# A change to a kernel

A Trainium2 kernel in raw Bass. Each change is traced through the code before it is run; then its result is given, and at the end why.

## The inputs

From the reference program:

~~~python
D_MODEL = 1024
BATCH = 1
SEQ = 256
DEPTH = 1
N_META = 16
D_MIX = D_MODEL
D_HYENA = D_MIX // 2
D_HGRN = D_MIX - D_HYENA
HYENA_ORDER = 2
SHORT_CONV = 3
FILTER_EMB = 33
FILTER_BANDS = (FILTER_EMB - 1) // 2
FILTER_HIDDEN = 64
DECAY_TARGET = 1e-2
FAST_DECAY_PCT = 0.3
SLOW_DECAY_PCT = 1.5
HGRN_HEAD_DIM = 128
HGRN_HEADS = D_HGRN // HGRN_HEAD_DIM
CHUNK = 64
N_GROUPS = 8
EXPERTS_PER_GROUP = 8
N_EXPERTS = N_GROUPS * EXPERTS_PER_GROUP
TOP_K = 2
D_EXPERT = D_MODEL // 2
MOE_BLOCK = 128
D_HYENA_PROJ = (HYENA_ORDER + 1) * D_HYENA
D_HGRN_PROJ = 5 * D_HGRN
D_IN_PROJ = D_HYENA_PROJ + D_HGRN_PROJ
EPS = 1e-6
DEPTH_2 = 2
N_MEM = 256
N_BRANCH = 5
BRANCH_WIDTH = D_MODEL // 2
N_HEADS = 4
HEAD_DIM = BRANCH_WIDTH // N_HEADS
SB_BLOCK = 128
GMLP_BLOCK = 128
GM_GROUPS = 4
CONV_WIDTH = 4
ROPE_BASE = 10000.0
_first_inputs = second_inputs
_narrow_inputs = second_inputs
_drawn_inputs = setup_inputs
def setup_inputs(seed=0):
    out = dict(first_inputs(seed))
    for name, value in second_inputs(seed + 1).items():
        if name != "x":
            out[name + "_2"] = value
    return out
def setup_inputs(seed=0):
    import zlib
    import numpy as np
    out = dict(_drawn_inputs(seed))
    spreads = {}
    factors = {'lb_bwd': 4.615,
     'b_fgate_2': 26.088,
     'hgrn_norm': 3.975,
     'filt_freq': 3.375,
     'hyena_norm': 2.772,
     'norm_ffn': 3.011}
    for name, (base, spread) in spreads.items():
        noise = np.random.default_rng([zlib.crc32(name.encode()), seed]).standard_normal(out[name].shape)
        drawn = base * np.exp(spread * noise) if base else spread * noise
        out[name] = jnp.asarray(drawn.astype(out[name].dtype))
    for name, factor in factors.items():
        out[name] = (out[name] * factor).astype(out[name].dtype)
    return out
~~~

## The kernel

This version passes the check below. Parts that the changes do not touch are left out, as marked.

~~~python
import math
from contextlib import ExitStack
import numpy as np
import concourse.bass as bass
from concourse import mybir
F32 = mybir.dt.float32
I32 = mybir.dt.int32
ALU = mybir.AluOpType
ACT = mybir.ActivationFunctionType
AX = mybir.AxisListType.X
P = 128
D = 1024
KD = D // P
SEQ = 256
META = 16
T = META + SEQ
HALF = D // 2
# ... lines 18 to 25 left out
NE, NG, EPG = 64, 8, 8
CAP = 32
GRP = 4
NGRP = NE // GRP
FE = HALF
LAYERS = 2
NH, HD = 4, 128
NC2 = SEQ // CH
NBR = 5
FG = 32
EPS = 1e-6
MAGIC = 12582912.0
TWO_PI_HI = 6.28125
TWO_PI_LO = 2 * math.pi - 6.28125
BIG = 1e30
SCALE = HD ** -0.5
WSLOT = 4096
# ... lines 43 to 48 stand in the diff
               ("ml_v",), ("ml_o",), ("ml_z",), ("rt_q", "rt_k"), ("rt_v",), ("gm_v",), ("rt_z", "gm_u"), ("gm_z",)]
ON_TOKENS = ("mem_v", "sb_v", "ml_v", "rt_v", "gm_v")
MERGE_ORDER = (4, 0, 1, 3, 2)
SHARED_W = 28300
class Pack:
    def __init__(self):
        self.parts, self.at, self.n = [], {}, 0
    def add(self, name, a):
        a = np.asarray(a, np.float32)
        full = np.zeros((P, a.shape[1]), np.float32)
        full[: a.shape[0]] = a
        self.at[name] = (self.n, a.shape[1])
        self.parts.append(full)
        self.n += a.shape[1]
    def array(self):
        return np.ascontiguousarray(np.concatenate(self.parts, axis=1))
def tiles_of(a):
# ... lines 66 to 68 left out
def shape_constants():
    c = Pack()
    i = np.arange(P)
    c.add("ident", np.eye(P))
    c.add("ones", np.ones((P, P)))
# ... lines 74 to 84 left out
    half = HD // 2
    inv = (np.float32(10000.0) ** (-(np.arange(half, dtype=np.float32) / np.float32(half)))).astype(np.float32)
# ... lines 87 to 92 left out
    c.add("slots", np.broadcast_to(np.arange(CAP)[None], (P, CAP)))
    c.add("eight", np.broadcast_to(np.arange(8)[None], (P, 8)))
    c.add("eps", np.full((P, 1), EPS))
# ... lines 96 to 99 left out
    earlier = np.zeros((P, SEQ))
# ... lines 101 to 104 left out
    for at, kt, qs in ((0, 0, np.arange(SEQ)), (SEQ, 1, np.arange(P, SEQ))):
# ... lines 106 to 132 left out
def cols(v):
    v = np.asarray(v)
    return v.reshape(-1, P).T
def first_params(a):
    c = Pack()
    c.add("norm_mix", cols(a["norm_mix"]))
    c.add("norm_ffn", cols(a["norm_ffn"]))
    c.add("norm_final", cols(a["norm_final"]))
    c.add("conv_w", cols(a["conv_w"]))
    c.add("conv_b", cols(a["conv_b"]))
    c.add("skip", cols(a["filt_skip"]))
    c.add("hyena_norm", cols(a["hyena_norm"]))
    c.add("lb", np.concatenate([cols(a["lb_fwd"]), cols(a["lb_bwd"])], axis=1))
    c.add("hgrn_norm", cols(a["hgrn_norm"]))
# ... lines 147 to 150 left out
def layer_params(a, l):
    c = Pack()
    c.add("norm_pre", cols(a["norm_pre_2"][l]))
    c.add("norm_post", cols(a["norm_post_2"][l]))
    c.add("mem_norm", cols(a["mem_norm_2"][l]))
    c.add("conv_q", cols(a["conv_q_2"][l]))
    c.add("conv_k", cols(a["conv_k_2"][l]))
# ... lines 158 to 160 left out
class Chain:
    def __init__(self, eng, sem):
        self.eng, self.sem, self.base, self.n = eng, sem, 0, 0
# ... lines 164 to 171 left out
    def end_turn(self, per):
        assert self.n == per, (self.sem, self.n)
class Layout:
    def __init__(self, arena, at=0):
        self.arena, self.at = arena, at
    def take(self, *dims):
        n = int(np.prod(dims))
        v = self.arena[:, self.at:self.at + n]
        self.at += n
        if len(dims) == 2:
            v = v.rearrange("p (a b) -> p a b", b=dims[1])
        elif len(dims) == 3:
            v = v.rearrange("p (a b c) -> p a b c", b=dims[1], c=dims[2])
        return v
def norm_squares(act, src, squares, done):
    act.activation(squares, src, ACT.Square).then_inc(done, 1)
def norm_sum(pe, ones, squares, n, out, done):
    for k in range(n):
        last = pe.matmul(out, ones, squares[:, k, :], start=(k == 0), stop=(k == n - 1))
    last.then_inc(done, 1)
def norm_rstd(act, chain, out, total, width, eps, done):
    chain.link(act.activation(out, total, ACT.Ln, bias=eps, scale=1.0 / width))
    act.activation(out, out, ACT.Exp, scale=-0.5).then_inc(done, 1)
def build_program(nc, d, spot):
    with ExitStack() as ctx:
        named = {}
        def sem(name):
            if name not in named:
                named[name] = nc.alloc_semaphore(name)
            return named[name]
        ring = ctx.enter_context(nc.sbuf_tensor("ring", [P, RING, WSLOT], F32))
        arena = ctx.enter_context(nc.sbuf_tensor("arena", [P, SHARED_W], F32))
        rounds = ctx.enter_context(nc.sbuf_tensor("rounds", [P, 2], I32))
        pos_i = ctx.enter_context(nc.sbuf_tensor("pos_i", [P, SEQ], I32))
        ps = ctx.enter_context(nc.psum_tensor("ps", [P, 8, 512], F32))
        lay = Layout(arena)
# ... lines 208 to 224 left out
        ident, ones, eps = C("ident"), C("ones"), C("eps")
        m1 = Layout(arena, free_at)
# ... lines 227 to 230 left out
        assert m1.at <= SHARED_W, m1.at
        scratch = ring[:, RING1:RING, :].rearrange("p a b -> p (a b)")
# ... lines 233 to 236 left out
        assert m2.at <= 2 * WSLOT
# ... lines 238 to 248 left out
        assert m3.at <= HG * TP
        JOB_AT, STEP_OF, JOB_ENDS, at = {}, {}, [], 0
# ... lines 251 to 257 left out
        MERGE_AT = at
        for _ in range(PAIRS // 2):
            at += 4
            JOB_ENDS.append(at)
        OUT_AT = at
        for _ in range(2):
            at += 4
            JOB_ENDS.append(at)
        JOBS = at
        NU = len(JOB_ENDS)
        assert JOBS % 2 == 0 and NU % RING2 == 0
        def job(name, i):
            return JOB_AT[name] + i * STEP_OF[name]
        ly = Layout(arena, free_at)
        w_if = ly.take(KD, FG + 4)
        y_all = ly.take(NBR, 4, SEQ)
# ... lines 274 to 279 stand in the diff
        xa_s = ly.take(8, 4)
        gm_st, gm_mv, gm_x = ly.take(2, 8), ly.take(2, 2), ly.take(2, P)
        rt_q, rt_k, rt_v = ly.take(4, SEQ), ly.take(4, SEQ), ly.take(2, HALF)
        r_mem = ly.at
        mem_t = ly.take(KD, SEQ)
        ml_qk = arena[:, r_mem:r_mem + 8 * SEQ]
# ... lines 286 to 294 stand in the diff
        gm_u, gm_v = la.take(4, SEQ), la.take(2, HALF)
        assert ly.at <= SHARED_W, (ly.at, SHARED_W)
        spare = ring[:, RING2:RING, :].rearrange("p a b -> p (a b)")
        lw = Layout(spare)
        sb_q, sb_k, sb_v = lw.take(4, SEQ), lw.take(4, SEQ), lw.take(2, HALF)
        sb_z, sb_sp, sb_w = lw.take(2, 3 * P), lw.take(3 * P), lw.take(3 * P)
        keyneg = lw.take(3 * P)
        r_three = lw.at
        lw = Layout(spare)
        wide = lw.take(8, SEQ + 4)
        wide_flat = spare[:, 0:8 * SEQ]
        ml_v = lw.take(2, HALF)
        ml_o = lw.take(4, SEQ)
        assert lw.at <= r_three
        lw = Layout(spare)
        hn_sq, hn_r = lw.take(4, SEQ), lw.take(4, SEQ)
# ... lines 311 to 319 left out
        assert lw.at <= (RING - RING2) * WSLOT
# ... lines 321 to 327 left out
        assert lw.at <= (RING - RING2) * WSLOT
# ... lines 329 to 333 left out
        def P2(l, name, i=0, rows=P, row=0):
            at, w = spot["layer"][name]
            return param2[row:row + rows, bass.ds(l * w_param2 + at + i, 1)]
# ... lines 337 to 348 left out
        def layers_sync(sp):
            with sp.Fori(0, LAYERS) as l:
                w2 = d["w_layers"]
                for u in range(NU):
                    s = u % RING2
                    before = JOB_ENDS[u - RING2] if u >= RING2 else JOB_ENDS[NU - RING2 + u] - JOBS
                    job_done(sp, l, before - 1)
                    width = 3072 if len(UNIT_AT) <= u < len(UNIT_AT) + PAIRS // 2 else WSLOT
                    sp.dma_start(ring[:, s, 0:width], w2[bass.ds(l * NU + u, 1), :, 0:width].rearrange("a p n -> (a p) n")).then_inc(sem(f"w3_in{s}"), 16)
            out = d["out"].rearrange("(k p) t -> p k t", p=P)
            for k in range(0, KD, 2):
                sp.wait_ge(sem("x_out"), LAYERS * KD + k + 2)
                sp.dma_start(out[:, k:k + 2, :], x_tok[:, k:k + 2, :]).then_inc(sem("out"), 16)
            sp.wait_ge(sem("out"), 16 * KD // 2)
        def layers_pe(pe):
            pe.sem_inc(sem("job"), JOBS)
            pe.sem_inc(sem("job_out0"), JOBS // 2)
            pe.sem_inc(sem("job_out1"), JOBS // 2)
            pe.sem_inc(sem("x_out"), KD)
            with pe.Fori(0, LAYERS) as l:
# ... lines 369 to 372 left out
                def strip(name, s, lhs=an):
# ... lines 374 to 376 left out
                    t = ring[:, u % RING2, :].rearrange("p (s k m) -> p s k m", s=4, k=KD)
# ... lines 378 to 384 left out
                def on_tokens(name, m, lhs=an):
# ... lines 386 to 388 left out
                    t = ring[:, u % RING2, :].rearrange("p (s k m) -> p s k m", s=4, k=KD)
# ... lines 390 to 394 left out
                def project(name, lhs=an):
                    for i in range(2 if name in ON_TOKENS else 4):
                        (on_tokens if name in ON_TOKENS else strip)(name, i, lhs)
                for k in range(KD):
                    w("sq_pre", KD, k + 1)
                    last = pe.matmul(ps[:, 3, 0:SEQ], ones, an[:, k, :], start=(k == 0), stop=(k == KD - 1))
# ... lines 401 to 419 left out
                for hd in range(NH):
# ... lines 421 to 426 left out
                    pe.matmul(bank[:, P:SEQ], ones, sb_sp[:, SEQ:3 * P], start=False, stop=True, skip_group_check=True).then_inc(sem("sr_ps"), 1)
# ... lines 428 to 445 left out
                for hd in range(NH):
# ... lines 447 to 452 left out
                    for st in range(2):
                        for mt in range(2):
                            last = pe.transpose(ps[:, 4 + hd % 2, mt * SEQ + st * P:mt * SEQ + (st + 1) * P],
                                                xa_l[:, hd % 2, st, mt * P:(mt + 1) * P], ident)
# ... lines 457 to 467 left out
                for k in range(KD):
                    last = pe.matmul(ps[0:FG + 4, 2, 0:SEQ], w_if[:, k, :], an[:, k, :], start=(k == 0), stop=(k == KD - 1))
# ... lines 470 to 473 left out
                for tt in range(2):
                    last = pe.matmul(ps[:, 3, 4 * tt:4 * tt + 4], ml_g[0:4, 0, tt * P:(tt + 1) * P], ident[0:4, 0:4], start=True, stop=True)
# ... lines 476 to 494 left out
                for hd in range(NH):
# ... lines 496 to 502 left out
                    causal_sum(ps[:, 4 + hd % 2, SEQ:2 * SEQ], lambda kt: ones, ml_w[:, hd % 2, :]).then_inc(sem("mo_ps"), 1)
# ... lines 504 to 515 left out
                for i, src in enumerate((rt_q, rt_q, rt_k, rt_k)):
                    pe.matmul(ps[:, 2 + i, :], C("rot"), xr(src[:, 2 * (i % 2):2 * (i % 2) + 2, :]), start=True, stop=True).then_inc(sem("rr_ps"), 1)
# ... lines 518 to 547 left out
                for p in range(PAIRS):
# ... lines 549 to 552 left out
                    t = ring[:, u % RING2, (p % 2) * 1536:(p % 2 + 1) * 1536].rearrange("p (k m) -> p k m", m=P)
                    j = MERGE_AT + 2 * p
                    evacuated(pe, l, j - 2)
                    for k in range(KD):
                        last = pe.matmul(ps[:, j % 2, 0:SEQ], t[:, k, :], an[:, k, :], start=(k == 0), stop=(k == KD - 1))
# ... lines 558 to 565 left out
                for i in range(KD + 1):
                    if i < KD:
# ... lines 568 to 570 left out
                        t = ring[:, u % RING2, :].rearrange("p (s k m) -> p s k m", s=4, k=KD)
# ... lines 572 to 578 left out
                    if i >= 1:
                        w("post_sq", KD, i)
                        last = pe.matmul(ps[:, 2, 0:SEQ], ones, post_sq[:, i - 1, :], start=(i == 1), stop=(i == KD))
                last.then_inc(sem("ss_post"), 1)
        def layers_act(act):
# ... lines 584 to 586 left out
            with act.Fori(0, LAYERS) as l:
# ... lines 588 to 591 left out
                def take(name, i, dst, scale=None):
                    j = job(name, i)
                    job_done(act, l, j)
                    src = ps[:, j % 2, :] if name in ON_TOKENS else ps[:, j % 2, 0:SEQ]
                    ins = act.mul(dst, src, scale) if scale else act.copy(dst, src)
                    ins.then_inc(sem(f"job_out{j % 2}"), 1)
# ... lines 598 to 601 left out
                for k in range(KD):
                    w("x_out", KD, k + 1)
                    act.activation(an[:, k, :], x_tok[:, k, :], ACT.Square).then_inc(sem("sq_pre"), 1)
                for dst, name in ((w_if, "w_if"), (gm_ws, "gm_ws")):
                    act.dma_start(xr(dst), d[name][bass.ds(l, 1)].rearrange("a p n -> (a p) n")).then_inc(sem("in_layer"), 16)
                act.dma_start(late, d["late"]).then_inc(sem("in_layer"), 16)
                act.dma_start(xr(gm_rows), d["gm_rows"][bass.ds(l, 1), :].rearrange("a n -> (a n)").partition_broadcast(P)).then_inc(sem("in_rows"), 16)
                w("ss_pre", 1, 1)
                norm_rstd(act, lc, rstd[:, 0:SEQ], ps[:, 3, 0:SEQ], D, eps, sem("pre_r"))
# ... lines 611 to 616 left out
                def sb_softplus(hd):
# ... lines 618 to 624 left out
                    act.activation(sb_sp, sb_sp, ACT.Ln, bias=ones[:, 0:1]).then_inc(sem("sb_ln"), 1)
# ... lines 626 to 657 left out
                link(act.activation(wide_flat, wide_flat, ACT.Ln, bias=ones[:, 0:1]))
# ... lines 659 to 662 left out
                act.activation(ml_g[0:4, 2, :], ml_g[0:4, 2, :], ACT.Ln, bias=ones[0:4, 0:1]).then_inc(sem("mg_l"), 1)
# ... lines 664 to 689 left out
                def head_rstd(tag, at):
                    w(f"{tag}_var", 1, 1)
                    link(act.activation(xr(hn_r), ps[:, at:at + 2, :].rearrange("p a b -> p (a b)"), ACT.Ln, bias=eps))
# ... lines 693 to 711 left out
                link(act.activation(gm_mv[:, :, 1], gm_mv[:, :, 1], ACT.Ln, bias=eps))
# ... lines 713 to 730 left out
                norm_rstd(act, lc, rstd[:, 0:SEQ], ps[:, 2, 0:SEQ], D, eps, sem("post_r"))
                lc.end_turn(per)
        def layers_dve(dve):
            vc = Chain(dve, sem("dve_layer_chain"))
            link, tick = vc.link, vc.tick
            link(dve.tensor_scalar(mean_of, ones, 1.0 / P, None, ALU.mult))
            start, per = vc.n, DVE_LINKS
            with dve.Fori(0, LAYERS) as l:
# ... lines 739 to 752 left out
                for k in range(KD):
                    dve.scalar_tensor_tensor(an[:, k, :], x_tok[:, k, :], P2(l, "norm_pre", k), rstd[:, 0:SEQ], ALU.mult, ALU.mult).then_inc(sem("pre_n"), 1)
                link(dve.tensor_scalar(keyneg, C("keymask"), BIG, -BIG, ALU.mult, ALU.add))
                for k in range(KD):
                    dve.scalar_tensor_tensor(mem_t[:, k, :], mem_raw[:, k, :], P2(l, "mem_norm", k), hn_mem, ALU.mult, ALU.mult).then_inc(sem("mem_n"), 1)
# ... lines 758 to 868 left out
                def head_scale(src, tag, y, done):
                    w(f"{tag}_r", 1, 1)
                    link(dve.tensor_tensor(xr(src), xr(src), xr(hn_r), ALU.mult))
                    dve.tensor_tensor(xr(y), xr(y), xr(src), ALU.mult).then_inc(sem(done), 1)
                w("ml_h", NH, NH)
                head_scale(ml_q, "mlh", y_all[:, 1], "ml_y")
                for i, src in enumerate((rt_q, rt_q, rt_k, rt_k)):
                    s = src[:, 2 * (i % 2):2 * (i % 2) + 2, :]
# ... lines 877 to 949 left out
        assert m1.at <= SHARED_W, m1.at
# ... lines 951 to 954 left out
        assert m4.at <= 3 * 4 * HALF
        m5 = Layout(ring[:, RING1 - 2:RING1, :].rearrange("p a b -> p (a b)"))
# ... lines 957 to 959 left out
        assert m5.at <= 2 * WSLOT
# ... lines 961 to 963 left out
        decay = m6.take(2, NCH)
        head_sq, hyena_sq = a[:, 0:4, :], a[:, 4:8, :]
        assert m6.at <= 2 * WSLOT
        e1 = Layout(arena, free_at)
        xn = e1.take(2, D)
        router = e1.take(KD, NG + NE)
        logits = e1.take(2, NG + NE)
        pick = e1.take(2, NE)
        slot_of = e1.take(2, NE)
        chosen = e1.take(2, NE)
        small = e1.take(24, 16)
        onehot = e1.take(2, P)
        weighted = e1.take(2, P)
        xg = e1.take(KD, P)
        back = e1.take(SEQ)
        gate_e = e1.take(FE)
# ... lines 980 to 986 stand in the diff
            return v.rearrange("p a b -> p (a b)")
        block_one = ExitStack()
        block = block_one.enter_context(nc.Block())
        def job_evacuated(eng, j):
            eng.wait_ge(sem(f"strip_out{j % 2}"), j // 2 + 1)
        def strip_at(j):
            return ps[:, j % 2, 0:T]
        @block.sync
        def _(sp):
            sp.dma_start(const, d["const"]).then_inc(sem("in_const"), 16)
            sp.dma_start(param1, d["param1"]).then_inc(sem("in_param1"), 16)
            for l in range(LAYERS):
                sp.dma_start(param2[:, l * w_param2:(l + 1) * w_param2], d["param2"][l]).then_inc(sem("in_param2"), 16)
            sp.dma_start(pos_i[:, :], d["positions"].partition_broadcast(P)).then_inc(sem("in_pos"), 16)
            sp.dma_start(feat[0:33, 0:T], d["features"][0:33, 0:T]).then_inc(sem("in_feat"), 16)
            sp.dma_start(fw1[0:33, :], d["filt_w1"]).then_inc(sem("in_feat"), 16)
            sp.dma_start(fw2[0:64, :], d["filt_w2"]).then_inc(sem("in_feat"), 16)
            sp.dma_start(xr(h), d["h"]).then_inc(sem("in_h"), 16)
            sp.dma_start(fw3[0:64, :, :], d["filt_w3"].rearrange("k (a b) -> k a b", b=HALF)).then_inc(sem("in_w3"), 16)
            sp.dma_start(xr(window), d["features"][:, T:T + 3 * HALF]).then_inc(sem("in_w3"), 16)
            sp.dma_start(four.rearrange("p a b c -> p (a b c)"), d["fourier"]).then_inc(sem("in_four"), 16)
            for u in range(10):
# ... lines 1009 to 1027 stand in the diff
            def strip(j, unit, s, rhs, n):
                if j % 4 == 0:
                    pe.wait_ge(sem(f"w1_in{unit % RING1}"), 16 * (unit // RING1 + 1))
                if j >= 2:
                    job_evacuated(pe, j - 2)
                w = ring[:, unit % RING1, :].rearrange("p (s k m) -> p s k m", s=4, k=KD)
                for k in range(KD):
                    last = pe.matmul(ps[:, j % 2, 0:n], w[:, s, k, :], rhs(k), start=(k == 0), stop=(k == KD - 1))
                last.then_inc(sem("strip"), 1)
            pe.wait_ge(sem("in_feat"), 48)
            pe.matmul(ps[0:64, 2, 0:T], fw1[0:33, :], zT[0:33, :], start=True, stop=True).then_inc(sem("hid"), 1)
            pe.wait_ge(sem("sq_mix"), 1)
            pe.wait_ge(sem("in_const"), 16)
            norm_sum(pe, ones, a, KD, ps[:, 3, 0:T], sem("ss_mix"))
            pe.wait_ge(sem("hid_act"), 1)
            pe.matmul(ps[0:64, 2, 0:T], fw2[0:64, :], hid[0:64, :], start=True, stop=True).then_inc(sem("hid"), 1)
            pe.wait_ge(sem("hid_act"), 2)
            pe.wait_ge(sem("in_w3"), 32)
            n = 0
            for tt in range(3):
                for c in range(4):
                    if n >= 4:
                        pe.wait_ge(sem("filt"), n - 3)
                    pe.matmul(ps[0:TW[tt], 4 + n % 4, :], hid[0:64, tt * P:tt * P + TW[tt]], fw3[0:64, c, :],
# ... lines 1052 to 1059 left out
            for o in range(2):
                for part, basis in ((0, cosm), (1, sinm)):
                    for ft in range(3):
# ... lines 1063 to 1066 left out
                        for tt in range(3):
                            last = pe.matmul(ps[0:TW[ft], 4 + n % 4, :], basis[0:TW[tt], tt, ft * P:ft * P + TW[ft]],
                                             filt[0:TW[tt], tt, 2 * part + o, :], start=(tt == 0), stop=(tt == 2))
# ... lines 1070 to 1073 left out
            def conv_stage(n):
                o, k = n // 8, n % 8
                if k == 0:
# ... lines 1077 to 1079 left out
                    for tt in range(3):
                        if tt == 2:
                            pe.wait_ge(sem("zt"), 3 * o + 1)
                        for c in range(4):
                            last = pe.transpose(ps[0:TW[tt], 2 + tt % 2, c * P:(c + 1) * P], conv[:, c, tt * P:tt * P + TW[tt]], ident)
                        last.then_inc(sem("zt_ps"), 1)
                elif k < 4:
# ... lines 1087 to 1090 left out
                    for part, basis in ((0, cosm), (1, sinm)):
                        for tt in range(3):
                            last = pe.matmul(ps[0:TW[ft], 4 + part, :], basis[0:TW[tt], tt, ft * P:ft * P + TW[ft]],
                                             zt[0:TW[tt], tt, :], start=(tt == 0), stop=(tt == 2))
# ... lines 1095 to 1105 left out
            for c in range(NCH):
# ... lines 1107 to 1112 left out
                for hd in range(NH):
                    last = pe.transpose(ps[0:CH, 6 + c % 2, hd * P:(hd + 1) * P], hg[:, 12 + hd, c * CH:(c + 1) * CH], ident)
# ... lines 1115 to 1117 left out
            def head_sum(hd):
                pe.wait_ge(sem("sq_head"), hd + 1)
                pe.matmul(ps[:, HEAD_BANKS[hd], 0:T], ones, head_sq[:, hd, :], start=True, stop=True).then_inc(sem("ss_head"), 1)
            job_evacuated(pe, HY + HG - 2)
            job_evacuated(pe, HY + HG - 1)
            for it in range(2 * NH):
# ... lines 1124 to 1136 left out
                for i in range(NCH - 1):
                    c = i + bwd
                    last = pe.transpose(ps[0:CH, 7, i * P:(i + 1) * P], f_kd[:, b, c * CH:(c + 1) * CH], ident)
# ... lines 1140 to 1157 left out
                    last = pe.matmul(ps[:, out, c * CH:(c + 1) * CH], vt[0:CH, c, hd * P:(hd + 1) * P],
                                     sc_m[0:CH, b, c * CH:(c + 1) * CH], start=(c == 0 and not bwd), stop=False, skip_group_check=True)
                    if c != (NCH - 1 if bwd else 0):
                        i = c if bwd else c - 1
                        last = pe.matmul(ps[:, out, c * CH:(c + 1) * CH], states[:, b, i * P:(i + 1) * P],
                                         f_qe[:, b, c * CH:(c + 1) * CH], start=False, stop=False, skip_group_check=True)
                last.then_inc(sem("scan_ps"), 1)
                if 3 * it + 5 < 16:
                    conv_stage(3 * it + 5)
                if it == 6:
                    pe.wait_ge(sem("sq_hy"), 1)
                    norm_sum(pe, ones, hyena_sq, 4, ps[:, 4, 0:T], sem("ss_hy"))
                    head_sum(0)
                    head_sum(1)
                if it == 7:
                    head_sum(2)
# ... lines 1174 to 1180 stand in the diff
            pe.sem_inc(sem("unit_free"), 2)
            norm_sum(pe, ones, a[:, :, 0:SEQ], KD, ps[:, 2, 0:SEQ], sem("ss_ffn"))
            pe.wait_ge(sem("normed_ffn"), KD)
            pe.wait_ge(sem("in_router"), 16)
            for tt in range(2):
                for k in range(KD):
                    last = pe.matmul(ps[:, 7, tt * (NG + NE):(tt + 1) * (NG + NE)], a[:, k, tt * P:(tt + 1) * P], router[:, k, :],
                                     start=(k == 0), stop=(k == KD - 1))
            last.then_inc(sem("logits_ps"), 1)
            n = 0
            for tt in range(2):
                for k in range(KD):
                    if n >= 4:
                        pe.wait_ge(sem("xn"), n - 3)
                    pe.transpose(ps[:, 3 + n % 4, 0:P], a[:, k, tt * P:(tt + 1) * P], ident).then_inc(sem("xn_ps"), 1)
                    n += 1
            pe.wait_ge(sem("chosen"), 1)
            pe.matmul(ps[:, 7, 0:NE], C("before"), chosen[:, 0, :], start=True, stop=True)
            pe.matmul(ps[:, 7, NE:2 * NE], ones, chosen[:, 0, :], start=True, stop=False)
# ... lines 1200 to 1250 stand in the diff
        def _(act):
            ac = Chain(act, sem("act_chain"))
            act.preload_act_table_set(LN_EXP)
            act.wait_ge(sem("in_h"), 16)
            norm_squares(act, xr(h), xr(a), sem("sq_mix"))
            act.wait_ge(sem("in_const"), 16)
            act.wait_ge(sem("ss_mix"), 1)
            norm_rstd(act, ac, rstd, ps[:, 3, 0:T], D, eps, sem("rstd_mix"))
            for i in range(2):
                act.wait_ge(sem("hid_arg"), i + 1)
                act.activation(hid[0:64, :], hid[0:64, :], ACT.Sin).then_inc(sem("hid_act"), 1)
            for j in range(HY + HG):
                if j == 4:
                    for n in range(12):
                        o, part, ft = n // 6, n // 3 % 2, n % 3
                        act.wait_ge(sem("spectrum_ps"), n + 1)
# ... lines 1267 to 1290 left out
            def head_rstd(hd):
                act.wait_ge(sem("ss_head"), hd + 1)
                norm_rstd(act, ac, head_sq[:, hd, :], ps[:, HEAD_BANKS[hd], 0:T], P, eps, sem("rstd_head"))
            for step in range(2 * NH + 1):
# ... lines 1295 to 1303 left out
                if step == 8:
                    act.wait_ge(sem("ss_hy"), 1)
                    norm_rstd(act, ac, rstd, ps[:, 4, 0:T], HALF, eps, sem("rstd_hy"))
# ... lines 1307 to 1319 left out
                    act.wait_ge(sem("z"), 12)
                    act.activation(hyena_sq, conv[:, 0:4, :], ACT.Square).then_inc(sem("sq_hy"), 1)
            head_squares(NH - 1)
            head_rstd(NH - 2)
            head_rstd(NH - 1)
            act.wait_ge(sem("strip_out0"), 20)
            act.wait_ge(sem("strip_out1"), 20)
            act.dma_start(xr(router), d["router"]).then_inc(sem("in_router"), 16)
            act.dma_start(xr(mem_raw), d["mem"]).then_inc(sem("in_mem"), 16)
            norm_squares(act, x_tok, an, sem("sq_ffn"))
            act.wait_ge(sem("ss_ffn"), 1)
            norm_rstd(act, ac, rstd[:, 0:SEQ], ps[:, 2, 0:SEQ], D, eps, sem("rstd_ffn"))
            for n in range(2 * KD):
                act.wait_ge(sem("xn_ps"), n + 1)
                act.copy(xn[:, n // KD, (n % KD) * P:(n % KD + 1) * P], ps[:, 3 + n % 4, 0:P]).then_inc(sem("xn"), 1)
            act.wait_ge(sem("route_arg"), 1)
# ... lines 1336 to 1342 stand in the diff
                with act.Fori(0, NGRP) as g:
# ... lines 1344 to 1357 stand in the diff
        def _(dve):
            vc = Chain(dve, sem("dve_chain"))
            link, tick = vc.link, vc.tick
            dve.memset(padded[:, :, 0:1], 0.0)
            dve.memset(padded[:, :, T + 1:T + 2], 0.0).then_inc(sem("edges"), 1)
            dve.wait_ge(sem("in_param1"), 16)
            for i in range(2):
                dve.wait_ge(sem("hid"), i + 1)
                ph, wr = hid[0:64, :], wrap[0:64, :]
                link(dve.tensor_scalar(ph, ps[0:64, 2, 0:T], P1(f"filt_b{i + 1}", rows=64), P1("filt_freq", rows=64), ALU.add, ALU.mult))
                link(dve.tensor_scalar(wr, ph, 0.5 / math.pi, MAGIC, ALU.mult, ALU.add))
                link(dve.tensor_scalar(wr, wr, -MAGIC, None, ALU.add))
                link(dve.scalar_tensor_tensor(ph, wr, -TWO_PI_HI, ph, ALU.mult, ALU.add))
                link(dve.scalar_tensor_tensor(ph, wr, -TWO_PI_LO, ph, ALU.mult, ALU.add))
                dve.tensor_scalar(ph, ph, math.pi * (1 - 1e-7), -math.pi * (1 - 1e-7), ALU.min, ALU.max).then_inc(sem("hid_arg"), 1)
                if i == 0:
# ... lines 1374 to 1379 left out
            for tt in range(3):
                for c in range(4):
                    dve.wait_ge(sem("filt_ps"), n + 1)
                    dve.tensor_tensor(filt[0:TW[tt], tt, c, :], ps[0:TW[tt], 4 + n % 4, :], window[0:TW[tt], tt, :], ALU.mult).then_inc(sem("filt"), 1)
# ... lines 1384 to 1416 left out
            for j in range(HY + HG):
                if j < HY:
                    job_evacuated(dve, j)
                    src = padded[:, j % 4, :]
                    y = conv[:, j, :]
                    link(dve.tensor_scalar(y, src[:, 0:T], P1("conv_w", j), P1("conv_b", j), ALU.mult, ALU.add))
                    link(dve.scalar_tensor_tensor(y, src[:, 1:T + 1], P1("conv_w", HY + j), y, ALU.mult, ALU.add))
                    dve.scalar_tensor_tensor(y, src[:, 2:T + 2], P1("conv_w", 2 * HY + j), y, ALU.mult, ALU.add).then_inc(sem("convolved"), 1)
# ... lines 1425 to 1438 left out
            def conv_stage(n):
                o, k = n // 8, n % 8
                if k == 0:
                    for tt in range(3):
                        dve.wait_ge(sem("zt_ps"), 3 * o + tt + 1)
                        dve.tensor_copy(zt[0:TW[tt], tt, :], ps[0:TW[tt], 2 + tt % 2, :]).then_inc(sem("zt"), 1)
# ... lines 1445 to 1548 left out
            for k in range(KD):
                dve.scalar_tensor_tensor(an[:, k, :], x_tok[:, k, :], P1("norm_ffn", k), rstd[:, 0:SEQ], ALU.mult, ALU.mult).then_inc(sem("normed_ffn"), 1)
# ... lines 1551 to 1564 left out
            dve.wait_ge(sem("logits_ps"), 1)
# ... lines 1566 to 1571 left out
            for tt in range(2):
                (link if tt else tick)(dve.tensor_reduce(e_sel[:, tt, :], pick[:, tt, :].rearrange("p (g e) -> p e g", g=NG), AX, ALU.add))
# ... lines 1574 to 1577 left out
            def spread(out, per_expert):
                for tt in range(2):
                    ins = dve.tensor_tensor(out[:, tt, :].rearrange("p (g e) -> p g e", g=NG), g_hot[:, tt, :].unsqueeze(2).to_broadcast([P, NG, EPG]),
                                            per_expert[:, tt, :].unsqueeze(1).to_broadcast([P, NG, EPG]), ALU.mult)
                    (link if tt else tick)(ins)
# ... lines 1583 to 1599 left out
            link(dve.tensor_scalar(first[:, 0, :], first[:, 0, :], 1.0 / CAP, 0.5 - 0.5 / CAP, ALU.mult, ALU.add))
# ... lines 1601 to 1603 left out
            n_rounds = dve.value_load(rounds[0:1, 0:1], min_val=1, max_val=SEQ // CAP)
            mc = Chain(dve, sem("expert_chain"))
            per = 4
            slots = C("slots").unsqueeze(1).to_broadcast([P, GRP, CAP])
            with dve.Fori(0, n_rounds) as r:
                with dve.Fori(0, NGRP) as g:
                    it = dve.snap(r * NGRP + g)
                    mc.turn(it, per, 0)
                    for tt in range(2):
                        mc.tick(dve.tensor_tensor(onehot[:, tt, :].rearrange("p (e s) -> p e s", e=GRP), slots,
                                                  slot_of[:, tt, bass.ds(g * GRP, GRP)].unsqueeze(2).to_broadcast([P, GRP, CAP]), ALU.is_equal))
                    dve.wait_ge(mc.sem, mc.base + mc.n)
                    for tt in range(2):
                        ins = dve.tensor_tensor(weighted[:, tt, :].rearrange("p (e s) -> p e s", e=GRP), onehot[:, tt, :].rearrange("p (e s) -> p e s", e=GRP),
                                                pick[:, tt, bass.ds(g * GRP, GRP)].unsqueeze(2).to_broadcast([P, GRP, CAP]), ALU.mult)
                    ins.then_inc(sem("onehot"), 1)
                    dve.wait_ge(sem("gather_ps"), it + 1)
                    for j in range(2):
                        dve.tensor_copy(xr(xg[:, 4 * j:4 * j + 4, :]), ps[:, 4 + j, :]).then_inc(sem("xg"), 1)
                    dve.wait_ge(sem("gate_exp"), it + 1)
                    mc.link(dve.tensor_scalar(gate_e, gate_e, 1.0, None, ALU.add))
# ... lines 1625 to 1633 stand in the diff
                    dve.wait_ge(sem("scatter_ps"), it + 1)
                    for k in range(0, KD, 2):
                        dve.tensor_tensor(x_tok[:, k:k + 2, :], x_tok[:, k:k + 2, :], ps[:, 4 + k // 2, :].rearrange("p (k t) -> p k t", k=2),
                                          ALU.add).then_inc(sem("scattered"), 1)
                    dve.wait_ge(sem("scattered"), it * 4 + 4)
                    mc.end_turn(per)
                dve.tensor_scalar(xr(slot_of), xr(slot_of), -float(CAP), None, ALU.add).then_inc(sem("round_end"), 1)
                dve.wait_ge(sem("round_end"), r + 1)
            dve.nop().then_inc(sem("experts_done"), 1)
            dve.wait_ge(sem("ss_final"), 1)
            dve.wait_ge(sem("rstd_final"), 1)
            for k in range(KD):
                dve.scalar_tensor_tensor(x_tok[:, k, :], x_tok[:, k, :], P1("norm_final", k), rstd[:, 0:SEQ], ALU.mult, ALU.mult).then_inc(sem("x_final"), 1)
        block_one.close()
        nc.clear_and_free_semaphores(list(named.values()))
        named.clear()
        nc.all_engine_barrier()
        with nc.Block() as block:
            @block.sync
            def _(sp):
                layers_sync(sp)
# ... lines 1655 to 1663 left out
INPUTS = ["const", "fourier", "features", "param1", "filt_w1", "filt_w2", "filt_w3", "h", "w_first", "router",
          "w_experts", "positions", "mem", "w_layers", "param2", "late", "w_if", "gm_ws", "gm_rows"]
# ... lines 1666 to 1669 left out
def units(s):
    return s.reshape(-1, 4, P, KD * P).transpose(0, 2, 1, 3).reshape(-1, P, WSLOT)
def expert_units(gate, up, down):
    out = np.empty((NGRP, 12, P, WSLOT), np.float32)
    for i, w in enumerate((gate, up)):
        out[:, 4 * i:4 * i + 4] = np.asarray(w).reshape(NGRP, GRP, 4, 2, P, FE).transpose(0, 2, 4, 3, 1, 5).reshape(NGRP, 4, P, WSLOT)
    out[:, 8:] = np.asarray(down).reshape(NGRP, GRP, 4, P, D).transpose(0, 2, 3, 1, 4).reshape(NGRP, 4, P, WSLOT)
    return out.reshape(NGRP * 12, P, WSLOT)
def layout(a):
# ... lines 1679 to 1686 left out
    router = np.concatenate([a["w_router_group"][0], a["w_router_expert"][0].reshape(D, NE)], axis=1)
    out["router"] = router.reshape(KD, P, NG + NE).transpose(1, 0, 2).reshape(P, -1)
    out["w_experts"] = expert_units(a["w_gate"][0], a["w_up"][0], a["w_down"][0])
# ... lines 1690 to 1703 left out
    for l in range(LAYERS):
# ... lines 1705 to 1714 left out
        pair = np.concatenate([gate, up], axis=3)[list(MERGE_ORDER)].transpose(1, 0, 2, 3).reshape(-1, 2, P, 1536).transpose(0, 2, 1, 3).reshape(-1, P, 3072)
        parts.append(np.concatenate([pair, np.zeros((len(pair), P, WSLOT - 3072), np.float32)], axis=2))
# ... lines 1717 to 1721 left out
    w_if = np.zeros((LAYERS, D, FG + 4), np.float32)
# ... lines 1723 to 1727 left out
def kernel(**inputs):
# ... lines 1729 to 1737 left out
    d["out"] = nc.dram_tensor("out", (D, SEQ), F32, kind="ExternalOutput").ap()
    build_program(nc, d, spot)
    r = run_bass_kernel_spmd(nc, [send], core_ids=[0])
    return r.results[0]["out"].T.reshape(1, SEQ, D)
~~~

## The check

Each version is built for the chip and then run in the instruction-level simulator with its race detector on. The run must end, and the outputs must be finite and agree with the reference within bounds. A version can fail by a data race, a semaphore race, a deadlock, NaN or inf, wrong values, a read of memory that it has not written, or a refusal by the build. The simulator fills memory that was never written with NaN and refuses most reads of bytes that still belong to an earlier tile.

## Change 1, to the kernel above

~~~diff
--- before.py
+++ after.py
@@ -43,6 +43,8 @@
 LN_EXP = "natural_log_exp_and_others"
 RING = 6
 RING1 = 4
+DEEP = 8
+DEEP_SLOTS = (2, 3, 4, 5, 6, 7, 0, 1)
 HEAD_BANKS = (2, 3, 5, 7)
 RING2 = 3
 UNIT_GROUPS = [("sb_q",), ("sb_k",), ("sb_v",), ("sb_z",), ("mem_k", "xa_q"), ("mem_v",), ("xa_z",), ("ml_q", "ml_k"),
@@ -274,6 +276,9 @@
         esig = ly.take(2, SEQ)
         gm_ws = ly.take(4, P)
         gm_rows = ly.take(3, HALF)
+        ly_mem_at = ly.at
+        mem_raw, hn_mem = ly.take(KD, SEQ), ly.take(SEQ)
+        ly_mem_end = ly.at
         mean_of = ly.take(P)
         n_lc = sum(w for _, w in spot["late"].values())
         late = ly.take(n_lc)
@@ -286,9 +291,7 @@
         la = Layout(arena, r_mem)
         ml_q, ml_k = la.take(4, SEQ), la.take(4, SEQ)
         r_two = ly.at
-        mem_sq = ly.take(KD, SEQ)
-        mem_raw = ly.take(KD, SEQ)
-        hn_mem = ly.take(SEQ)
+        ly.take(KD, SEQ)
         la = Layout(arena, r_two)
         xa_l, xa_t = la.take(2, 2, SEQ), la.take(2, 2, SEQ)
         la = Layout(arena, r_two)
@@ -980,7 +983,11 @@
         mid = e1.take(FE)
         mid_t = e1.take(FE // P, P)
         y_slot = e1.take(D)
-        assert e1.at <= SHARED_W
+        more_at = SHARED_W - (DEEP - RING) * WSLOT
+        assert e1.at <= ly_mem_at and ly_mem_end <= more_at, (e1.at, ly_mem_at, ly_mem_end, more_at)
+        def deep_slot(n):
+            q = DEEP_SLOTS[n % DEEP]
+            return ring[:, q, :] if q < RING else arena[:, more_at + (q - RING) * WSLOT:more_at + (q - RING + 1) * WSLOT]
         x_tok = h[:, :, META:T]
         an = a[:, :, 0:SEQ]
         def xr(v):
@@ -1009,19 +1016,18 @@
                 if u >= RING1:
                     sp.wait_ge(sem("strip"), 4 * (u - RING1 + 1))
                 sp.dma_start(ring[:, u % RING1, :], d["w_first"][u]).then_inc(sem(f"w1_in{u % RING1}"), 16)
-            def expert_unit(v, g, free):
-                s = (v + 2) % RING
-                sp.wait_ge(sem("unit_free"), free + v + 1)
-                src = d["w_experts"][bass.ds(g * 12 + v, 1), :, :].rearrange("a p n -> (a p) n")
-                sp.dma_start(ring[:, s, :], src).then_inc(sem(f"w2_in{s}"), 16)
-            for v in range(12):
-                expert_unit(v, 0, 0)
+            def expert_unit(n, g, free):
+                sp.wait_ge(sem("unit_free"), free + n + 1)
+                src = d["w_experts"][bass.ds(g * 24 + n, 1), :, :].rearrange("a p n -> (a p) n")
+                sp.dma_start(deep_slot(n), src).then_inc(sem(f"w2_in{n % DEEP}"), 16)
+            for n in range(24):
+                expert_unit(n, 0, 0)
             sp.wait_ge(sem("rounds"), 1)
             n_rounds = sp.value_load(rounds[0:1, 0:1], min_val=1, max_val=SEQ // CAP)
-            with sp.Fori(1, n_rounds * NGRP) as it:
-                g = sp.snap(it % NGRP)
-                for v in range(12):
-                    expert_unit(v, g, it * 12)
+            with sp.Fori(1, n_rounds * (NGRP // 2)) as it:
+                g = sp.snap(it % (NGRP // 2))
+                for n in range(24):
+                    expert_unit(n, g, it * 24)
             sp.wait_ge(sem("in_param2"), 16 * LAYERS)
         @block.tensor
         def _(pe):
@@ -1174,7 +1180,7 @@
             head_sum(NH - 1)
             pe.wait_ge(sem("mixed_hg"), NH)
             pe.wait_ge(sem("mixed_hy"), NH)
-            pe.sem_inc(sem("unit_free"), 4)
+            pe.sem_inc(sem("unit_free"), DEEP - 2)
             for j in range(HY + HG, HY + HG + KD):
                 strip(j, j // 4, j % 4, lambda k: conv[:, k, META:T] if k < 4 else hg[:, k - 4, TP - SEQ:TP], SEQ)
             pe.wait_ge(sem("sq_ffn"), 1)
@@ -1200,51 +1206,53 @@
             pe.matmul(ps[:, 7, NE:2 * NE], C("before"), chosen[:, 1, :], start=False, stop=True)
             pe.matmul(ps[:, 7, 2 * NE:3 * NE], ones, chosen[:, 0, :], start=True, stop=False)
             pe.matmul(ps[:, 7, 2 * NE:3 * NE], ones, chosen[:, 1, :], start=False, stop=True).then_inc(sem("slots_ps"), 1)
+            pe.wait_ge(sem("sq_mem"), 1)
+            norm_sum(pe, ones, an, KD, ps[:, 2, 0:SEQ], sem("ss_mem"))
             pe.wait_ge(sem("rounds"), 1)
             n_rounds = pe.value_load(rounds[0:1, 0:1], min_val=1, max_val=SEQ // CAP)
             with pe.Fori(0, n_rounds) as r:
-                with pe.Fori(0, NGRP) as g:
-                    it = pe.snap(r * NGRP + g)
-                    pe.wait_ge(sem("onehot"), it + 1)
-                    for k in range(KD):
+                with pe.Fori(0, NGRP // 2) as g:
+                    pair = pe.snap(r * (NGRP // 2) + g)
+                    for half in range(2):
+                        it = pe.snap(pair * 2 + half)
+                        pe.wait_ge(sem("onehot"), it + 1)
+                        for k in range(KD):
+                            for tt in range(2):
+                                last = pe.matmul(ps[:, 4 + k // 4, (k % 4) * P:(k % 4 + 1) * P], xn[:, tt, k * P:(k + 1) * P],
+                                                 onehot[:, tt, :], start=(tt == 0), stop=(tt == 1))
+                        last.then_inc(sem("gather_ps"), 1)
                         for tt in range(2):
-                            last = pe.matmul(ps[:, 4 + k // 4, (k % 4) * P:(k % 4 + 1) * P], xn[:, tt, k * P:(k + 1) * P],
-                                             onehot[:, tt, :], start=(tt == 0), stop=(tt == 1))
-                    last.then_inc(sem("gather_ps"), 1)
-                    for tt in range(2):
-                        last = pe.transpose(ps[:, 7, tt * P:(tt + 1) * P], weighted[:, tt, :], ident)
-                    last.then_inc(sem("back_ps"), 1)
-                    pe.wait_ge(sem("xg"), 2 * it + 2)
-                    for v in range(8):
-                        s = (v + 2) % RING
-                        pe.wait_ge(sem(f"w2_in{s}"), it * 32 + (v // RING + 1) * 16)
-                        w = ring[:, s, :].rearrange("p (k e n) -> p k e n", k=2, n=FE)
-                        for k in range(2):
-                            for e in range(GRP):
-                                last = pe.matmul(ps[CAP * e:CAP * (e + 1), v // 4, :], xg[:, (v % 4) * 2 + k, CAP * e:CAP * (e + 1)],
-                                                 w[:, k, e, :], start=(v % 4 == 0 and k == 0), stop=(v % 4 == 3 and k == 1))
-                        last.then_inc(sem("unit_free"), 1)
-                    pe.wait_ge(sem("mid"), it + 1)
-                    for c in range(FE // P):
-                        last = pe.transpose(ps[:, 6, c * P:(c + 1) * P], mid[:, c * P:(c + 1) * P], ident)
-                    last.then_inc(sem("mid_ps"), 1)
-                    pe.wait_ge(sem("mid_t"), it + 1)
-                    for v in range(8, 12):
-                        s = (v + 2) % RING
-                        pe.wait_ge(sem(f"w2_in{s}"), it * 32 + (v // RING + 1) * 16)
-                        w = ring[:, s, :].rearrange("p (e n) -> p e n", n=D)
-                        for half in range(2):
-                            for e in range(GRP):
-                                last = pe.matmul(ps[CAP * e:CAP * (e + 1), 2 + half, :], mid_t[:, v - 8, CAP * e:CAP * (e + 1)],
-                                                 w[:, e, half * 512:(half + 1) * 512], start=(v == 8), stop=(v == 11))
-                        last.then_inc(sem("unit_free"), 1)
-                    pe.wait_ge(sem("y_slot"), 2 * it + 2)
-                    for k in range(KD):
-                        last = pe.matmul(ps[:, 4 + k // 2, (k % 2) * SEQ:(k % 2 + 1) * SEQ], y_slot[:, k * P:(k + 1) * P], back,
-                                         start=True, stop=True)
-                    last.then_inc(sem("scatter_ps"), 1)
-            pe.wait_ge(sem("sq_mem"), 1)
-            norm_sum(pe, ones, mem_sq, KD, ps[:, 1, 0:SEQ], sem("ss_mem"))
+                            last = pe.transpose(ps[:, 7, tt * P:(tt + 1) * P], weighted[:, tt, :], ident)
+                        last.then_inc(sem("back_ps"), 1)
+                        pe.wait_ge(sem("xg"), 2 * it + 2)
+                        for v in range(8):
+                            n = half * 12 + v
+                            pe.wait_ge(sem(f"w2_in{n % DEEP}"), pair * 48 + (n // DEEP + 1) * 16)
+                            w = deep_slot(n).rearrange("p (k e n) -> p k e n", k=2, n=FE)
+                            for k in range(2):
+                                for e in range(GRP):
+                                    last = pe.matmul(ps[CAP * e:CAP * (e + 1), v // 4, :], xg[:, (v % 4) * 2 + k, CAP * e:CAP * (e + 1)],
+                                                     w[:, k, e, :], start=(v % 4 == 0 and k == 0), stop=(v % 4 == 3 and k == 1))
+                            last.then_inc(sem("unit_free"), 1)
+                        pe.wait_ge(sem("mid"), it + 1)
+                        for c in range(FE // P):
+                            last = pe.transpose(ps[:, 6, c * P:(c + 1) * P], mid[:, c * P:(c + 1) * P], ident)
+                        last.then_inc(sem("mid_ps"), 1)
+                        pe.wait_ge(sem("mid_t"), it + 1)
+                        for v in range(8, 12):
+                            n = half * 12 + v
+                            pe.wait_ge(sem(f"w2_in{n % DEEP}"), pair * 48 + (n // DEEP + 1) * 16)
+                            w = deep_slot(n).rearrange("p (e n) -> p e n", n=D)
+                            for cols in range(2):
+                                for e in range(GRP):
+                                    last = pe.matmul(ps[CAP * e:CAP * (e + 1), 2 + cols, :], mid_t[:, v - 8, CAP * e:CAP * (e + 1)],
+                                                     w[:, e, cols * 512:(cols + 1) * 512], start=(v == 8), stop=(v == 11))
+                            last.then_inc(sem("unit_free"), 1)
+                        pe.wait_ge(sem("y_slot"), 2 * it + 2)
+                        for k in range(KD):
+                            last = pe.matmul(ps[:, 4 + k // 2, (k % 2) * SEQ:(k % 2 + 1) * SEQ], y_slot[:, k * P:(k + 1) * P], back,
+                                             start=True, stop=True)
+                        last.then_inc(sem("scatter_ps"), 1)
             pe.wait_ge(sem("sq_final"), 1)
             norm_sum(pe, ones, an, KD, ps[:, 0, 0:SEQ], sem("ss_final"))
         @block.scalar
@@ -1336,7 +1344,10 @@
             act.activation(small[:, 4:6, 0:8], small[:, 4:6, 0:8], ACT.Exp).then_inc(sem("route_exp"), 1)
             act.activation(small[:, 14:16, 0:1], small[:, 14:16, 0:1], ACT.Exp).then_inc(sem("route_exp"), 1)
             act.wait_ge(sem("in_mem"), 16)
-            norm_squares(act, mem_raw, mem_sq, sem("sq_mem"))
+            act.wait_ge(sem("logits_ps"), 1)
+            norm_squares(act, mem_raw, an, sem("sq_mem"))
+            act.wait_ge(sem("ss_mem"), 1)
+            norm_rstd(act, ac, hn_mem, ps[:, 2, 0:SEQ], D, eps, sem("rstd_mem"))
             act.wait_ge(sem("rounds"), 1)
             n_rounds = act.value_load(rounds[0:1, 0:1], min_val=1, max_val=SEQ // CAP)
             with act.Fori(0, n_rounds) as r:
@@ -1344,14 +1355,12 @@
                     it = act.snap(r * NGRP + g)
                     act.wait_ge(sem("back_ps"), it + 1)
                     act.copy(back, ps[:, 7, 0:SEQ]).then_inc(sem("back"), 1)
-                    act.wait_ge(sem("unit_free"), it * 12 + 6 + 4)
+                    act.wait_ge(sem("unit_free"), it * 12 + DEEP + 4)
                     act.activation(gate_e, ps[:, 0, :], ACT.Exp, scale=-1.0).then_inc(sem("gate_exp"), 1)
                     act.wait_ge(sem("mid_ps"), it + 1)
                     act.copy(xr(mid_t), ps[:, 6, :]).then_inc(sem("mid_t"), 1)
             act.wait_ge(sem("experts_done"), 1)
             norm_squares(act, x_tok, an, sem("sq_final"))
-            act.wait_ge(sem("ss_mem"), 1)
-            norm_rstd(act, ac, hn_mem, ps[:, 1, 0:SEQ], D, eps, sem("rstd_mem"))
             act.wait_ge(sem("ss_final"), 1)
             norm_rstd(act, ac, rstd[:, 0:SEQ], ps[:, 0, 0:SEQ], D, eps, sem("rstd_final"))
         @block.vector
@@ -1625,9 +1634,9 @@
                     mc.link(dve.reciprocal(gate_e, gate_e))
                     dve.tensor_tensor(gate_e, ps[:, 0, :], gate_e, ALU.mult).then_inc(sem("gated"), 1)
                     dve.wait_ge(sem("gated"), it + 1)
-                    dve.wait_ge(sem("unit_free"), it * 12 + 6 + 8)
+                    dve.wait_ge(sem("unit_free"), it * 12 + DEEP + 8)
                     dve.tensor_tensor(mid, gate_e, ps[:, 1, :], ALU.mult).then_inc(sem("mid"), 1)
-                    dve.wait_ge(sem("unit_free"), it * 12 + 6 + 12)
+                    dve.wait_ge(sem("unit_free"), it * 12 + DEEP + 12)
                     for half in range(2):
                         dve.tensor_copy(y_slot[:, half * 512:(half + 1) * 512], ps[:, 2 + half, :]).then_inc(sem("y_slot"), 1)
                     dve.wait_ge(sem("back"), it + 1)
~~~

### Trace

1. The diff in order.
- `DEEP = 8` and `DEEP_SLOTS` name eight weight slots.
- `mem_raw, hn_mem` move to just after `gm_rows`. `mem_sq` goes, and a bare `ly.take(KD, SEQ)` stays at `r_two`.
- `deep_slot` maps slots 6 and 7 to the top 8192 words of `arena`.
- The sync loop handles 24 units per trip, on semaphores `w2_in0..7`.
- The early `unit_free` credit goes from 4 to `DEEP - 2`.
- The PE loop takes pairs of groups. The memory norm moves before the experts, on bank 2 with squares in `an`.
- ACT does the memory norm early. The `unit_free` offsets of ACT and DVE become `DEEP`.

2. Layout space. From `free_at`, `ly` takes 288 (`w_if`), 5120 (`y_all`), 512, 512 and 1536, so `ly_mem_at` is `free_at`+7968. `e1` takes 2048+576+144+128·3+384+256·2+1024+256+512·3+1024 = 7888, which clears the first half of the assert by 80 words. `ly_mem_end` is `free_at`+10272 and `more_at` is 28300−8192 = 20108, so the second half asks `free_at` ≤ 9836. `free_at` rests on left-out lines. The `ly` total is unchanged: before, 2048+2048+256 at `r_two`; now 2304 earlier plus 2048. The aliases at `r_two` need 1024+1024 (`xa_l`, `xa_t`) and 1024+1024 (`gm_u`, `gm_v`), which 2048 covers exactly.

3. Ring arithmetic. Unit n of a trip waits for `free + n + 1`. Total credit is 6+2 = 8, so global unit N starts once N−7 units are consumed, meaning unit N−8 is finished. Because 24 % 8 = 0, N−8 held the same slot. Units 0..5 go to slots 2,3,4,5,6,7 on the early credit, and 6 and 7 go to slots 0 and 1 after the second `sem_inc`. Slots 0 and 1 hold units 8 and 9 of `w_first`, which feed strips 32..39. The second `sem_inc` sits after the strips and after `pe.wait_ge(sem("sq_ffn"), 1)`, which depends on ACT having seen all 40 `strip_out`. Those slots are therefore free.

4. Waits on `w2_in`. Each slot receives three units per pair, 48 counts. Pair 0, n=0 waits 16; n=11 (slot index 3) waits 32; n=23 (index 7) waits 48. Pair 1, n=0 waits 64. The last pair of eight rounds, 63, ends at 63·48+48 = 3072. The next DMA on a semaphore starts only after PE freed the slot, which follows its wait, so two increments never mix. Source index `g * 24 + n` with g ≤ 7 tops at 191, within 192; half h of pair g is group 2g+h, matching `it`.

5. Could SP stall? Its prologue issues 24 units before reading `rounds`. Unit 23 needs 24 = 8+16 credits, given in half 1 of pair 0 at v=3. PE reads `rounds` itself, and nothing printed makes `rounds` depend on SP's weights. The trip counts agree: SP does 8·`n_rounds` trips in total, PE the same.

6. Offsets on the consumers. `gate_exp` waits `it*12 + 12`: credit 8 plus four units of group `it`, so bank 0 is final. `mid` waits +16 and `y_slot` +20, meaning eight and twelve units. All are right for odd `it` too, since `unit_free` advances 12 per half. `cols` and `half` are plain loop names inside the tensor function and break no printed use there.

7. Memory norm, buffer. ACT overwrites `an` with squares of `mem_raw`. Who still reads `an`? PE's logits matmuls, closed by the new `act.wait_ge(sem("logits_ps"), 1)`, and PE's sixteen transposes, closed by ACT's loop up to `xn_ps` 16. DVE's `normed_ffn` writes come before both. PE reads the squares after `sq_mem`. The next write to `an` is `sq_final`, which ACT issues after its wait on `ss_mem`.

8. Memory norm, PSUM. Bank 2 last held `ss_ffn`. ACT read it in `rstd_ffn`; DVE used that for `normed_ffn`, on which PE waited. The next writers are the down matmuls into banks 2 and 3. They follow `mid_t`, an ACT copy issued after the linked `Ln`; its `mid_ps` trigger also follows `gate_exp`. The xn transposes use banks 3 to 6 and the slot counts bank 7, so no bank is shared here. The Trainium skill's PSUM page reports an error for two engines on one bank and quadrant at once; the semaphores exclude that.

9. A cycle from the new PE wait on `sq_mem`? ACT reaches it after `xn_ps`, `route_arg`, the exponentials, `in_mem` and `logits_ps`. PE has already issued `logits_ps`, the transposes and `slots_ps` when it comes to that wait, and the DVE inputs of `chosen` come from `logits_ps`. No cycle shows.

10. Survival of `mem_raw` and `hn_mem`. The DMA is issued after `strip_out0` and `strip_out1` reach 20 each, so all strips are evacuated and `conv` and `hg` have been read. `e1` lies below, slots 6 and 7 above by the assert. In the second block nothing in the printed `ly` shares that range, and the block boundary orders the read of `hn_mem`.

11. First use of slots 6 and 7. The early credit lets DMAs write `arena[20108:28300]` after `mixed_hg` and `mixed_hy`, while strips 32..39 still read `conv[:, k]` and `hg[:, k-4]`. Do those lie there? `m1` starts at `free_at`, but the lines of its takes are left out. With the assert's `free_at` ≤ 9836, 12·272 words of `conv` and 20·320 of `hg` (if `T` rounds to 320) would end by 19500 if taken first, below 20108. If enough precedes them that the parts these strips read reach past 20108, the DMA would race with PE. The printed lines do not decide this. Other work in that range should be finished at the two mixed waits.

12. Weighing. Counts, banks and `an` all close. The riskiest access is the early DMA into slots 6 and 7; it is held by the two mixed waits, and only the hidden placement of `conv` and `hg` could break it, as a data race. The second doubt is the hidden `free_at` in the new assert. The forecast is that it passes.

Verdict before the run: it passes the check (chance of passing: 75 in 100).

### Result

The version passed the check. It also gave the right result on a Trainium2 chip.

## Why change 1 passed

A near version failed with a data race:

~~~text
PsumBankConflict: PSUM bank conflict (core 0): PE WRITE(ps) and the earlier Activation READ(ps) both use PSUM bank 1, partitions 0-31, and nothing orders them: the earlier instruction is Activation instruction #152 and engine PE is only synchronized with Activation instructions through #151.
Prior Instruction I-1981 : ACT Activation wait:S[ss_mem]>=1 out=[dt.float32@arena_set+17673:[[28300, 128], [1, 256]]] in=[dt.float32@ps_set+512:[[4096, 128], [1, 256]], dt.float32@arena_set+2281:[[28300, 128], [1, 1]], 0.0009765625, 0] func=ActivationFunctionType.Ln  update:S[act_chain]++1
[cut]
~~~

From that version to this one:

~~~diff
--- before.py
+++ after.py
@@ -1208,5 +1208,5 @@
             pe.matmul(ps[:, 7, 2 * NE:3 * NE], ones, chosen[:, 1, :], start=False, stop=True).then_inc(sem("slots_ps"), 1)
             pe.wait_ge(sem("sq_mem"), 1)
-            norm_sum(pe, ones, an, KD, ps[:, 1, 0:SEQ], sem("ss_mem"))
+            norm_sum(pe, ones, an, KD, ps[:, 2, 0:SEQ], sem("ss_mem"))
             pe.wait_ge(sem("rounds"), 1)
             n_rounds = pe.value_load(rounds[0:1, 0:1], min_val=1, max_val=SEQ // CAP)
@@ -1348,5 +1348,5 @@
             norm_squares(act, mem_raw, an, sem("sq_mem"))
             act.wait_ge(sem("ss_mem"), 1)
-            norm_rstd(act, ac, hn_mem, ps[:, 1, 0:SEQ], D, eps, sem("rstd_mem"))
+            norm_rstd(act, ac, hn_mem, ps[:, 2, 0:SEQ], D, eps, sem("rstd_mem"))
             act.wait_ge(sem("rounds"), 1)
             n_rounds = act.value_load(rounds[0:1, 0:1], min_val=1, max_val=SEQ // CAP)
~~~

The place most easily broken is the PSUM bank of the memory sum, now formed before the expert loop. ACT's `Ln` in `norm_rstd(act, ac, hn_mem, ps[:, 2, 0:SEQ], ...)` reads it while PE may already run group 0. PE's waits between its sum and the gate and up matmuls are `rounds`, `onehot`, `xg` and `w2_in`. DVE copies `xg` before its `gate_exp` wait, so none of them implies that `Ln`.

Units v=4..7 write `ps[..., v // 4, :]`, bank 1. The near version put the sum there. Its message names ACT's read of bank 1 at `ps_set+512` and says PE is synchronized only through #151, likely the `sq_mem` square, while the read is #152. The PE write, cut from the message, is likely the first up matmul, whose e=0 rows are partitions 0-31.

Bank 2 is first rewritten at v=8, after `pe.wait_ge(sem("mid_t"), it + 1)`. ACT issues that copy after the `Ln`; `mid` itself needs `gate_exp`, also later on ACT. The original kept bank 1 safe by summing after the loop.

The rule is the message's bank and quadrant ordering; the Trainium skill's PSUM page says such an overlap is a hardware error. The near version on a chip: not run.

The trace in hindsight. The forecast was right. Step 8 decided it: it names the down matmuls as bank 2's next writers and `mid_t` as the guard. 

Step 2 left `free_at` open. The near message places `hn_mem` at 17673; if the layout is shared, as the two-line difference implies, `ly_mem_at` is 15625 and `free_at` 7657. Then `e1` ends at 15545 and `ly_mem_end` is 17929, both within the assert.

Step 11 rested on left-out takes of `m1`. The pass settles that the checker saw no race with slots 6 and 7. Step 9's chain to `chosen` also rested partly on left-out DVE lines; the run ended, so no cycle exists. Step 12 ranked the slots above the bank, where the near version actually broke.

To carry over. When a PSUM reduction is moved ahead of a loop, find the loop's first writer of that bank and check that a wait before that writer implies the reduction's reader on the other engine has finished.
